# A change to a kernel

A Trainium2 kernel in raw Bass. Each change is traced through the code before it is run; then its result is given, and at the end why.

## The inputs

From the reference program:

~~~python
D_MODEL = 1024
BATCH = 1
SEQ = 512
DEPTH = 1
CTX_LEN = 256
GRID_W = 64
ATTN_HEADS = 8
ATTN_KV_HEADS = 2
ATTN_GROUP = ATTN_HEADS // ATTN_KV_HEADS
HEAD_DIM = 128
ROPE_AXIS_DIM = HEAD_DIM // 2
ROPE_THETA = 10000.0
Q_BLOCK = 128
GDN_HEADS = 8
GDN_DK = 128
GDN_DV = 128
GDN_CHUNK = 64
SHORT_CONV = 3
D_FF = 2816
FFN_CONV = 3
NORM_EPS = 1e-6
ATTN_Q_W = ATTN_HEADS * HEAD_DIM
ATTN_KV_W = ATTN_KV_HEADS * HEAD_DIM
GDN_QK_W = GDN_HEADS * GDN_DK
GDN_V_W = GDN_HEADS * GDN_DV
GDN_CONV_W = 2 * GDN_QK_W + GDN_V_W
IN_SPLITS = (ATTN_KV_W, ATTN_KV_W, GDN_CONV_W, 2 * GDN_HEADS, 2 * GDN_HEADS, ATTN_Q_W, GDN_V_W, 2 * D_MODEL)
CTX_COLS = 2 * ATTN_KV_W + GDN_CONV_W + 4 * GDN_HEADS
IN_COLS = CTX_COLS + ATTN_Q_W + GDN_V_W + 2 * D_MODEL
DEPTH_2 = 2
CHUNK = 64
D_MIX = D_MODEL
POOL_WIDTH = D_MIX // 4
DIFF_WIDTH = D_MIX // 2
GLA_WIDTH = D_MIX // 4
POOL_WINDOWS = (2, 4, 8, 16)
POOL_GROUPS = len(POOL_WINDOWS)
POOL_GDIM = POOL_WIDTH // POOL_GROUPS
EPS = 1e-6
def setup_inputs(seed=0):
    out = dict(first_inputs(seed))
    for name, value in second_inputs(seed + 1).items():
        if name != "x":
            out[name + "_2"] = value
    return out
def setup_inputs(seed=0):
    import zlib
    import numpy as np
    out = dict(_drawn_inputs(seed))
    spreads = {}
    factors = {'q_norm_w': 8.0,
     'k_norm_w': 8.0,
     'gdn_norm_w': 5.855,
     'ffn_conv_b': 4.752,
     'diff_lq2_2': 5.708,
     'gla_b_gate_2': 3.51,
     'gla_norm_g_2': 3.23}
    for name, (base, spread) in spreads.items():
        noise = np.random.default_rng([zlib.crc32(name.encode()), seed]).standard_normal(out[name].shape)
        drawn = base * np.exp(spread * noise) if base else spread * noise
        out[name] = jnp.asarray(drawn.astype(out[name].dtype))
    for name, factor in factors.items():
        out[name] = (out[name] * factor).astype(out[name].dtype)
    return out
~~~

## The kernel

This version passes the check below. Parts that the changes do not touch are left out, as marked.

~~~python
from contextlib import ExitStack, nullcontext
import concourse.bass as bass
import numpy as np
from concourse import mybir
F32 = mybir.dt.float32
F32R = mybir.dt.float32r
ALU = mybir.AluOpType
ACT = mybir.ActivationFunctionType
AX_X = mybir.AxisListType.X
P = 128
D = 1024
KD = D // P
LAT, CTX = 512, 256
TOK = LAT + CTX
TT, TL = TOK // P, LAT // P
EPS = 1e-6
HD = 128
# ... lines 18 to 32 left out
RING = 4
UNIT = 8 * P
MOD_FIRST = 16
# ... lines 36 to 38 left out
def _vec_columns():
    at = 0
    for name, n in (("c", 16), ("b_mod", 48), ("q_norm", 1), ("k_norm", 1), ("conv_qkv", 72),
# ... lines 42 to 48 left out
TAB = {}
def _table_columns():
    at = 0
    for name, n in (("eps", 1), ("sel", 3), ("ones", P), ("ident", P), ("le", P), ("ge", P), ("lt", P), ("gt", P),
                    ("one_up", 16), ("one_lo", 16), ("ident32", 32), ("join_up", LEVELS * 16), ("join_lo", LEVELS * 16),
                    ("rot", P), ("ones64", P), ("causal64", P),
                    ("keep", LAT), ("inv_count", 2 * LAT),
                    ("mask_q", P), ("mask_k", P)):
        TAB[name] = at
# ... lines 58 to 64 stand in the diff
    def put(name, a):
        t[:, TAB[name]:TAB[name] + a.shape[1]] = a
    put("ident", (r == c) * 1.0)
    put("ones", np.ones((P, P)))
    put("le", (r <= c) * 1.0)
    put("ge", (r >= c) * 1.0)
    put("lt", (r < c) * 1.0)
# ... lines 72 to 74 left out
    lo = [((c32 // b) % 2 == 0) & (r32 // b == c32 // b + 1) for b in (1, 2, 4, 8, 16)]
# ... lines 76 to 78 left out
    put("one_lo", lo[0][:, ~odd[0]] * -1.0)
# ... lines 80 to 107 left out
    def one(self):
        self.total += 1
        return self.sem, 1
# ... lines 111 to 113 left out
    def at(self, n):
        return self.sem, self.base + n
def build(nc, t_vecs, t_mats, t_tabs, t_rope, t_x, t_w, out):
    with ExitStack() as top:
        signals = {}
        def sig(name):
            if name not in signals:
                signals[name] = Signal(top.enter_context(nc.semaphore(name)))
            return signals[name]
        joint = []
        def stage_block():
            return nullcontext(joint[-1]) if joint else nc.Block()
        def stage_end():
# ... lines 127 to 129 left out
        def sb(ctx, name, *shape):
            taken[name] = taken.get(name, 0) + 1
            name = name if taken[name] == 1 else f"{name}_{taken[name]}"
            return ctx.enter_context(nc.sbuf_tensor(name, [P, *shape], F32))
        def sbr(ctx, name, *shape):
            taken[name] = taken.get(name, 0) + 1
            name = name if taken[name] == 1 else f"{name}_{taken[name]}"
            return ctx.enter_context(nc.sbuf_tensor(name, [P, *shape], F32R))
        def far_pair(ctx, name, *shape):
            taken[name] = taken.get(name, 0) + 1
            return tuple(ctx.enter_context(nc.sbuf_tensor(f"{name}_{part}{taken[name]}", [P, *shape], F32R, side="right"))
                         for part in ("hi", "lo"))
        def as_f32(a):
            return a.bitcast(F32)
        ring = sb(top, "ring", RING, UNIT)
        w_hi, w_lo = sbr(top, "w_hi", 2, UNIT), sbr(top, "w_lo", 2, UNIT)
        vecs = sb(top, "vecs", NVEC)
        tabs = sb(top, "tabs", NTAB)
        mod = sb(top, "mod", 48, 2)
        ps = top.enter_context(nc.psum_tensor("ps", [P, 8, 512], F32))
        def vec(name, i=0, n=1):
            return vecs[:, VEC[name] + i:VEC[name] + i + n]
        def tab(name, i=0, n=P):
# ... lines 153 to 164 stand in the diff
        for layer in range(DEPTH2):
            part, at_unit = {}, 0
            for kind, n in (("pin", 2), ("gq", 1), ("gk", 1), ("gr", 2), ("gg", 1), ("dq", DH2), ("dk", DH2),
                            ("gv", 2), ("dv", 4)):
                part[kind] = t_w[f"in2_{layer}"][at_unit:at_unit + n]
                at_unit += n
            by_head = [part[kind][h:h + 1] for h in range(DH2) for kind in ("dk", "dq")]
            t_w = {**t_w, f"in2_{layer}": sum([part["gg"], part["gk"], part["gq"], part["gv"], part["dv"]] + by_head +
                                              [part["pin"], part["gr"]], [])}
            for name in ("in2", "out2", "mlp1a", "mlp2a", "mlp1b", "mlp2b"):
                add(f"{name}_{layer}")
        n_split = [n - sum(whole[:n]) for n in range(len(units))]
        loaded = [top.enter_context(nc.semaphore(f"unit_loaded{s}")) for s in range(RING)]
        unit_used, hi_ok, lo_ok = sig("unit_used"), sig("w_hi_made"), sig("w_lo_made")
        at = {"issued": 0, "used": 0, "hi": 0, "lo": 0}
        def stream_weights(sp, n_stage, ahead=RING, beyond=0):
            at["stage_end"] = unit_used.base + max(n_stage, 1) - (0 if ahead else 1) + beyond
            last = min(at["used"] + n_stage + ahead, len(units))
            for n in range(at["issued"], last):
                m = n - RING
                if m >= 0 and whole[m]:
                    sp.wait_ge(unit_used.sem, m + 1)
                elif m >= 0:
                    sp.wait_ge(lo_ok.sem, n_split[m] + 1)
                w = units[n]
                sp.dma_start(ring[:, n % RING, 0:w.shape[1]], w).then_inc(loaded[n % RING], 16)
            at["issued"] = last
# ... lines 192 to 197 left out
        def split_hi(act, j):
            for n, slot, width in ready_to_split("hi", j):
                act.wait_ge(loaded[n % RING], 16 * (n // RING + 1))
                if n >= 2:
                    act.wait_ge(unit_used.sem, n - 1)
                nc.scalar.copy(w_hi[:, slot, 0:width], ring[:, n % RING, 0:width]).then_inc(*hi_ok.one())
        def split_lo(dve, j):
            for n, slot, width in ready_to_split("lo", j):
                dve.wait_ge(hi_ok.sem, n_split[n] + 1)
                if n >= 2:
                    dve.wait_ge(unit_used.sem, n - 1)
                nc.vector.tensor_tensor(w_lo[:, slot, 0:width], ring[:, n % RING, 0:width],
                                        as_f32(w_hi[:, slot, 0:width]), ALU.subtract).then_inc(*lo_ok.one())
        def unit(pe):
            n = at["used"]
            at["used"] += 1
            if whole[n]:
                pe.wait_ge(loaded[n % RING], 16 * (n // RING + 1))
                return ring[:, n % RING, :]
            pe.wait_ge(lo_ok.sem, n_split[n] + 1)
            return w_hi[:, n_split[n] % 2, :], w_lo[:, n_split[n] % 2, :]
        def pair(n):
            return ps[:, 2 * (n % 4):2 * (n % 4) + 2, :].rearrange("p b n -> p (b n)")
        def product(pe, w, src, dst, n_tok, k0=0, nk=KD, start=True, stop=True):
            for k in range(nk):
                for wi, xi in ((0, 0), (0, 1), (1, 0)):
                    for a, b in ((0, min(n_tok, LAT)), (LAT, n_tok)):
                        if a < b:
                            mm = nc.tensor.matmul(dst[:, a:b], w[wi][:, k * P:(k + 1) * P],
                                                  src[xi][:, k0 + k, a:b], start=start and k == wi == xi == 0,
                                                  stop=stop and k == nk - 1 and wi == 1)
            return mm
        def product_tok(pe, w, src, dst_of, n_tiles, cols, k0=0, nk=KD, start=True, stop=True):
            for t in range(n_tiles):
                for k in range(nk):
                    for xi, wi in ((0, 0), (0, 1), (1, 0)):
                        mm = nc.tensor.matmul(dst_of(t), src[xi][:, k0 + k, t * P:(t + 1) * P],
                                              w[wi][:, k * cols:(k + 1) * cols],
                                              start=start and k == wi == xi == 0,
                                              stop=stop and k == nk - 1 and xi == 1)
            return mm
        def mod_rows(pe, half, dst):
            w = unit(pe)
            for k in range(4):
# ... lines 242 to 293 stand in the diff
                    act.wait_ge(*cleared.at(1))
                    nc.scalar.activation(cs[:, :, 0:2], vec("c", 0, 16).rearrange("p (k v) -> p k v", v=2),
# ... lines 296 to 346 stand in the diff
                                               sig("norm_rstd"))
            scaled, high, low = sig("norm_scaled"), sig("norm_hi"), sig("norm_low")
            parts = [(0, LAT)] + ([(LAT, TOK)] if n_tok > LAT else [])
            np_ = len(parts)
            split = dst is not src
            sq = sb(ctx, "norm_sq_buf", 2, n_tok)
            root = sb(ctx, "norm_root_buf", n_tok)
            acc = pair(2)
            def norm_act(act):
                if not summed:
                    for k in range(KD):
                        if k > 1:
                            act.wait_ge(*sum_ok.at(k - 1))
                        nc.scalar.activation(sq[:, k % 2, :], src[:, k, 0:n_tok], ACT.Square).then_inc(*sq_ok.one())
                act.wait_ge(*sum_ok.at(0 if summed else KD))
                nc.scalar.activation(root[:], acc[:, 0:n_tok], ACT.Sqrt, scale=1.0 / D,
                                     bias=tab("eps", 0, 1)).then_inc(*root_ok.one())
# ... lines 364 to 374 left out
            def norm_pe(pe):
                if not summed:
                    for k in range(KD):
                        pe.wait_ge(*sq_ok.at(k + 1))
# ... lines 379 to 381 left out
                        mm.then_inc(*sum_ok.one())
            def norm_dve(dve):
                def low_parts(k):
                    for p, (a, b) in enumerate(parts):
                        dve.wait_ge(*high.at(np_ * k + p + 1))
                        x, hi, lo = sq[:, k % 2, a:b], as_f32(dst[0][:, k, a:b]), dst[1][:, k, a:b]
# ... lines 388 to 393 left out
                dve.wait_ge(*root_ok.at(1))
                nc.vector.reciprocal(root[:], root[:]).then_inc(*rstd_ok.one())
                split_lo(dve, 1)
                dve.wait_ge(*rstd_ok.at(1))
                for k in range(KD):
                    if split and k > 1:
                        dve.wait_ge(*low.at(np_ * (k - 1)))
                    for p, (a, b) in enumerate(parts):
                        y = sq[:, k % 2, a:b] if split else dst[:, k, a:b]
                        nc.vector.scalar_tensor_tensor(
                            out=y, in0=src[:, k, a:b], scalar=scale_of(k, p),
                            in1=root[:, a:b], op0=ALU.mult, op1=ALU.mult).then_inc(*scaled.one())
# ... lines 406 to 410 left out
        def product_of_norm(pe, w, src, dst, first=1):
            low = sig("norm_low")
            for k in range(KD):
                pe.wait_ge(*low.at(k + first))
# ... lines 415 to 417 left out
        def stage_norm(src, dst, n_tok, *args, store=None, **kwargs):
            scaled, stored = sig("norm_scaled"), sig("norm_stored")
            with ExitStack() as s:
                norm_act, norm_pe, norm_dve = norm_steps(s, src, dst, n_tok, *args, **kwargs)
                with stage_block() as block:
                    @block.sync
                    def _(sp):
                        stream_weights(sp, 0)
# ... lines 426 to 430 left out
                    @block.scalar
                    def _(act):
                        norm_act(act)
                    @block.tensor
                    def _(pe):
                        norm_pe(pe)
                    @block.vector
# ... lines 438 to 447 stand in the diff
            items = [(kk[:, i, :], TOK, "k_norm") for i in range(KV_HEADS)] + \
# ... lines 449 to 455 stand in the diff
                rope = sb(s, "rope", 2 * LAT)
                with stage_block() as block:
# ... lines 458 to 472 stand in the diff
                                        nk=4, start=a == 0, stop=a == 1).then_inc(*unit_used.one())
                        for n in range(n_items + 2):
                            if 0 < n < n_items:
                                w = unit(pe)
                                pe.wait_ge(*evac.at(max(n, 2)))
                                product(pe, w, h, pair(n % 2), items[n][1]).then_inc(*unit_used.one())
                            if 1 <= n <= n_items:
                                i = n - 1
                                pe.wait_ge(*sq_ok.at(i + 1))
                                if i > 0:
                                    pe.wait_ge(*root_ok.at(i))
                                for a, b in ((0, LAT), (LAT, items[i][1])):
                                    if a < b:
                                        mm = nc.tensor.matmul(pair(2)[:, a:b], ones, sq[:, i % 2, a:b],
                                                              start=True, stop=True)
                                mm.then_inc(*ss_ok.one())
                            if n >= 2:
                                i = n - 2
                                pe.wait_ge(*n_ok.at(i + 1))
                                if i > 1:
                                    pe.wait_ge(*sin_ok.at(i - 1))
                                nc.tensor.matmul(ps[:, 6 + i % 2, :], tab("rot"), items[i][0][:, 0:LAT],
# ... lines 495 to 517 stand in the diff
                                act.wait_ge(*evac.at(n + 2 if n else 1))
                                nc.scalar.activation(sq[:, n % 2, 0:m], src, ACT.Square).then_inc(*sq_ok.one())
                            if n > 0:
                                i = n - 1
                                m = items[i][1]
                                act.wait_ge(*ss_ok.at(i + 1))
                                if i > 1:
                                    act.wait_ge(*n_ok.at(i - 1))
                                nc.scalar.activation(root[:, i % 2, 0:m], pair(2)[:, 0:m], ACT.Sqrt,
# ... lines 527 to 552 stand in the diff
                                dve.wait_ge(*root_ok.at(i + 1))
                                nc.vector.reciprocal(root[:, i % 2, 0:m], root[:, i % 2, 0:m]).then_inc(*rs_ok.one())
                                dve.wait_ge(*rs_ok.at(i + 1))
                                nc.vector.scalar_tensor_tensor(out=src, in0=src, scalar=vec(gain),
                                                               in1=root[:, i % 2, 0:m], op0=ALU.mult,
                                                               op1=ALU.mult).then_inc(*n_ok.one())
                            if n >= 2:
# ... lines 560 to 567 left out
                    def _(pool):
                        pool.wait_ge(*rope_in.at(16))
                        for i in range(n_items):
# ... lines 571 to 575 left out
                            nc.gpsimd.tensor_tensor(x, x, t1[:, i % 2, :], ALU.add).then_inc(*done.one())
            stage_end()
        def stage_attention(q, kk, vtok, pt, spill):
# ... lines 579 to 584 left out
            scale = HD ** -0.5
            with ExitStack() as s:
# ... lines 587 to 593 left out
                with stage_block() as block:
# ... lines 595 to 635 left out
                    def _(dve):
                        def maximum(i):
                            dve.wait_ge(*s_ok.at(i + 1))
                            nc.vector.reduce_max(mx[:, i:i + 1], pair(i % 2)[:, 0:TOK], AX_X).then_inc(*max_ok.one())
# ... lines 640 to 644 left out
                        for i in range(n_items):
                            dve.wait_ge(*exp_ok.at(i + 1))
                            nc.vector.reciprocal(rinv[:, i:i + 1], rsum[:, i:i + 1]).then_inc(*rinv_ok.one())
# ... lines 648 to 654 left out
                    def _(act):
                        def exponentials(i):
# ... lines 657 to 659 left out
                            nc.scalar.activation(pr[:, i % 2, :], pair(i % 2)[:, 0:TOK], ACT.Exp, scale=scale,
                                                 bias=nmx[:, i:i + 1],
                                                 accum_out=rsum[:, i:i + 1]).then_inc(*exp_ok.one())
                        exponentials(0)
                        for i in range(n_items):
# ... lines 665 to 670 left out
                            nc.scalar.copy(pt[:, :, t * P:(t + 1) * P],
                                           pt_bank[:, 0:TOK].rearrange("p (k c) -> p k c", c=P)).then_inc(*tev.one())
                            if t == TL - 1:
# ... lines 674 to 676 left out
                                nc.scalar.copy(o[:, h % 2, :], ps[:, 6, :]).then_inc(*o_ok.one())
                        split_hi(act, 0)
            stage_end()
        def stage_gdn_inputs(h, q, kk, v, beta, log_a, spare, spill):
            sq_ok, ss_ok, root_ok, rs_ok, scaled = (sig("qk_sq"), sig("qk_ss"), sig("qk_root"),
                                                    sig("qk_rstd"), sig("qk_normed"))
            sq, root = (spare[:].rearrange("p t n -> p (t n)")[:, a * 2 * TOK:(a + 1) * 2 * TOK]
# ... lines 684 to 696 left out
            with ExitStack() as s:
# ... lines 698 to 703 left out
                with stage_block() as block:
# ... lines 705 to 713 left out
                    def _(pool):
                        nc.gpsimd.memset(cb[:], 0.0).then_inc(*pad_ok.one())
                        for k in range(KD):
                            if k >= 2:
                                pool.wait_ge(*spilled[k % 2].at(16 * (k // 2)))
                            nc.gpsimd.tensor_tensor(hw[:, k % 2, :], as_f32(h[0][:, k, 0:LAT]),
                                                    as_f32(h[1][:, k, 0:LAT]), ALU.add).then_inc(*whole_ok.one())
                    @block.tensor
                    def _(pe):
# ... lines 723 to 727 left out
                        for n in range(n_items):
# ... lines 729 to 731 left out
                            product(pe, w, h, pair(n % 3), width(n)).then_inc(*unit_used.one())
# ... lines 733 to 751 left out
                    def _(act):
# ... lines 753 to 774 left out
                        for n in range(n_items):
# ... lines 776 to 786 left out
                            if 0 <= i < n_unit:
# ... lines 788 to 790 left out
                                nc.scalar.activation(root[:, i % 2, 0:width(i)], pair(3)[:, 0:width(i)], ACT.Sqrt,
                                                     bias=tab("eps", 0, 1)).then_inc(*root_ok.one())
# ... lines 793 to 1424 left out
                            nc.tensor.matmul(own(g) if ahead(n) else aux(g), tab("le" if g < 2 else "ge"), au(g),
                                             start=True, stop=True).then_inc(*pD.one())
# ... lines 1427 to 1738 left out
        def stage_project(src, x, nk, gain_of=None, load=None, sums=True, split=None, first_gain=None, arrival=None,
                          scaled_to=None):
# ... lines 1741 to 1976 left out
        def stage_mixer(layer, u, x, first_gain, rstd, mats, mix):
# ... lines 1978 to 2007 left out
            def bank(n):
                return n if n < 3 else (n - HEAD) % 2
# ... lines 2010 to 2019 left out
            with ExitStack() as s:
# ... lines 2021 to 2053 left out
                with stage_block() as block:
# ... lines 2055 to 2257 left out
                    def _(act):
# ... lines 2259 to 2341 left out
                        for s in range(SLOTS):
# ... lines 2343 to 2368 left out
                            if s in (2, 4):
                                p = (s - 2) // 2
                                act.wait_ge(*back_ok.at(BACK_OF_GLA[p]))
                                nc.scalar.activation(mix[:, 6 + p, :], ps[:, 2, :], ACT.Copy,
                                                     scale=vec("gla_norm", 2 * layer + p)).then_inc(*back_evac.one())
                            elif s % 2 == 1 and s > 1:
                                h = (s - 3) // 2
                                act.wait_ge(*back_ok.at(BACK_OF_HEAD[h]))
                                nc.scalar.activation(mix[:, 2 + h, :], ps[:, 2, :], ACT.Copy,
                                                     scale=gain[:, h:h + 1]).then_inc(*back_evac.one())
                            if s % 2 == 0 and s > 0:
                                h = (s - 2) // 2
                                act.wait_ge(*sq_ok.at(TL * (h + 1)))
                                nc.scalar.activation(oss[:, TL * h:TL * h + TL], oss[:, TL * h:TL * h + TL], ACT.Sqrt,
                                                     bias=tab("eps", 0, 1)).then_inc(*hroot_ok.one())
                    @block.vector
                    def _(dve):
# ... lines 2386 to 2494 left out
                        def probabilities(i):
                            n = (i % TL + 1) * P
                            dve.wait_ge(*exp_ok.at(2 * i + 2))
                            nc.vector.reciprocal(rinv[:, i, :], rsum[:, i, :]).then_inc(*rinv_ok.one())
# ... lines 2499 to 2503 left out
                            nc.vector.scalar_tensor_tensor(out=pr[:, i % 2, 0, 0:n], in0=pr[:, i % 2, 1, 0:n],
                                                           scalar=wt[:, i:i + 1], in1=pr[:, i % 2, 0, 0:n],
                                                           op0=ALU.mult, op1=ALU.add).then_inc(*prob_ok.one())
                        def head_scaled(h):
                            dve.wait_ge(*hroot_ok.at(h + 1))
                            r = oss[:, TL * h:TL * h + TL]
                            nc.vector.reciprocal(r, r).then_inc(*hrs_ok.one())
# ... lines 2511 to 2514 left out
                        for s in range(SLOTS):
# ... lines 2516 to 2518 left out
                            if s == SLOTS - 3 or s == SLOTS - 2:
# ... lines 2520 to 2522 left out
                                nc.vector.tensor_tensor_scan(cs_[:, tile, 16:16 + LAT],
                                                             ones[:, 0:1].to_broadcast([P, LAT]), pin[:, tile, :], 0.0,
                                                             ALU.mult, ALU.add).then_inc(*scan_ok.one())
# ... lines 2526 to 2530 left out
                            if starting:
                                maximum(starting[0])
                                if s == 0:
                                    dve.wait_ge(*a_ok.at(11))
                                    nc.vector.reciprocal(gss[:], gss[:]).then_inc(*d_ok.one())
# ... lines 2536 to 2559 left out
        def stage_mlp1(z, mid, n_tiles, rstd, fresh):
            evac, high, squared, low = sig("gemm_evac"), sig("mid_hi"), sig("qk_sq"), sig("mid_lo")
            root_ok, rs_ok = sig("norm_root"), sig("norm_rstd")
            with ExitStack() as s:
                r = sb(s, "relu", 2, LAT)
                r2 = sb(s, "relu_sq", 2, LAT)
                with stage_block() as block:
# ... lines 2567 to 2578 left out
                    def _(act):
# ... lines 2580 to 2582 left out
                        for n in range(n_tiles):
# ... lines 2584 to 2586 left out
                            nc.scalar.activation(mid[0][:, n, :], r[:, n % 2, :],
                                                 ACT.Square).then_inc(*high.one())
                    @block.vector
                    def _(dve):
                        split_lo(dve, 1)
                        if fresh:
                            dve.wait_ge(*root_ok.at(1))
                            nc.vector.reciprocal(rstd[:], rstd[:]).then_inc(*rs_ok.one())
                            dve.wait_ge(*rs_ok.at(1))
                        for n in range(n_tiles):
# ... lines 2597 to 2606 left out
                            nc.vector.tensor_tensor(mid[1][:, n, :], r2[:, n % 2, :], as_f32(mid[0][:, n, :]),
                                                    ALU.subtract).then_inc(*low.one())
            stage_end()
        def stage_final(y, store):
            sum_ok, root_ok, rs_ok, row_ok, copied = (sig("norm_sum"), sig("norm_root"), sig("norm_rstd"),
# ... lines 2612 to 2614 left out
            with ExitStack() as s:
                r = sb(s, "final_rstd", TL)
                row = sb(s, "final_row", LAT)
                with stage_block() as block:
# ... lines 2619 to 2629 left out
                    def _(act):
                        act.wait_ge(*sum_ok.at(0))
                        nc.scalar.activation(r[:], ps[:, 4, 0:TL], ACT.Sqrt, scale=1.0 / D,
                                             bias=tab("eps", 0, 1)).then_inc(*root_ok.one())
                        act.wait_ge(*row_ok.at(2))
                        nc.scalar.copy(row[:], ps[:, 6, :]).then_inc(*copied.one())
                    @block.tensor
                    def _(pe):
                        pe.wait_ge(*rs_ok.at(1))
                        for bank in (5, 6):
                            for t in range(TL):
                                mm = nc.tensor.matmul(ps[:, bank, t * P:(t + 1) * P], r[:, t:t + 1].to_broadcast([P, P]),
                                                      ident, start=True, stop=True)
                            mm.then_inc(*row_ok.one())
                    @block.vector
                    def _(dve):
                        dve.wait_ge(*root_ok.at(1))
                        nc.vector.reciprocal(r[:], r[:]).then_inc(*rs_ok.one())
                        dve.wait_ge(*row_ok.at(1))
# ... lines 2649 to 2658 left out
            stage_end()
        def lat_mod(j):
            return lambda k, part: mod[:, j * KD + k, part:part + 1]
# ... lines 2662 to 2666 left out
        with ExitStack() as s:
            o_tok = sb(s, "o_tok", TL, GH * P)
            with ExitStack() as s2:
                gv_ = sb(s2, "gdn_v", GH, TOK)
                gk_ = sb(s2, "gdn_k", GH, TOK)
                gq_ = sb(s2, "gdn_q", GH, LAT)
                beta = sb(s2, "gdn_beta", 2, TT, GH)
                log_a = sb(s2, "gdn_log_a", 2, TT, GH)
# ... lines 2675 to 2683 stand in the diff
                joint.append(s.enter_context(nc.Block()))
                stage_gdn(gq_, gk_, gv_, beta, log_a, o_tok)
            mats = sb(s, "mats", 6 * P)
            with ExitStack() as s2:
                y = sb(s2, "y", KD, LAT)
                gate = sb(s2, "merge_gates", 2, LAT)
                with ExitStack() as s3:
# ... lines 2691 to 2693 left out
                    stage_gdn_out(h, o_tok, gdn, attn, y, mats, spill_h, spill_attn)
                    stage_merge(h, attn, gdn, y, gate)
                x = o_tok[:].rearrange("p t n -> p (t n)").rearrange("p (k n) -> p k n", k=KD)
                stage_project(y, x, KD, gain_of=lambda n: mod[:, 2 * KD + n, 0:1], load=t_x,
                              arrival=last_merge(y, gate))
            normed = ExitStack()
            u = far_pair(normed, "u", KD, LAT)
            rstd = sb(s, "rstd", LAT)
            gain2 = sb(s, "final_norm1", KD)
            with ExitStack() as s2:
                mid = split_pair(s2, "mid", KF, LAT)
                stage_up(u, mid, (x, u, LAT, lat_mod(4), lat_mod(3)), gain2)
                stage_project(mid, x, KF, gain_of=lambda n: mod[:, 5 * KD + n, 0:1],
                              split=(u, lambda n: gain2[:, n:n + 1]), first_gain=lambda n: vec("final", n))
# ... lines 2708 to 2739 left out
def kernel(**inputs):
# ... lines 2741 to 2746 left out
    def put(name, a, at=0):
# ... lines 2748 to 2777 left out
    ak, av, qkv, db, da, aq, z, gates = [w[:, o[n]:o[n + 1]] for n in range(8)]
# ... lines 2779 to 2781 left out
    mod = _units(i["w_mod"][0], 2 * P, 4)
# ... lines 2783 to 2803 left out
        for s, half in enumerate("ab"):
# ... lines 2805 to 2811 left out
    t_w = {}
# ... lines 2813 to 2831 left out
~~~

## The check

Each version is built for the chip and then run in the instruction-level simulator with its race detector on. The run must end, and the outputs must be finite and agree with the reference within bounds. A version can fail by a data race, a semaphore race, a deadlock, NaN or inf, wrong values, a read of memory that it has not written, or a refusal by the build. The simulator fills memory that was never written with NaN and refuses most reads of bytes that still belong to an earlier tile.

## Change 1, to the kernel above

~~~diff
--- before.py
+++ after.py
@@ -58,7 +58,7 @@
         at += n
     return at
 NTAB = _table_columns()
-NTAB_FIRST = TAB["ident"]
+NTAB_FIRST = TAB["le"]
 def shape_tables():
     r, c = np.arange(P)[:, None], np.arange(P)[None, :]
     t = np.zeros((P, NTAB), np.float32)
@@ -153,12 +153,17 @@
             return tabs[:, TAB[name] + i:TAB[name] + i + n]
         ident, ones = tab("ident"), tab("ones")
         units, whole = [], []
+        def whole_unit(n):
+            return whole[n]
         def add(name, split=True):
             units.extend(t_w[name])
             whole.extend([not split] * len(t_w[name]))
+        first = [t_w["mod_first"][2 * g + half] for p in range(KD // 2) for g in (p, KD // 2 + p) for half in range(2)]
+        av, rest = t_w["attn_in"][0:2], t_w["attn_in"][2:]
+        t_w = {**t_w, "mod_first": first[:-2], "mod_last": first[-2:], "attn_first": rest[0:1], "attn_in": av + rest[1:]}
         add("mod_first", split=False)
-        av, rest = t_w["attn_in"][0:2], t_w["attn_in"][2:]
-        t_w = {**t_w, "attn_in": rest[0:1] + av + rest[1:]}
+        add("attn_first")
+        add("mod_last", split=False)
         add("attn_in")
         for name in ("gates", "gdn_in", "z", "merge", "out", "up", "down"):
             add(name)
@@ -242,52 +247,54 @@
                 mm = nc.tensor.matmul(dst[32 * k:32 * k + 32, :], cs[:, 4 * half + k, :],
                                       w[:, k * 2 * P:(k + 1) * 2 * P], start=half == 0, stop=half == 1)
             mm.then_inc(*unit_used.one())
-        def mod_columns(g, rows, bank, turned):
-            for c in range(2):
-                j = 2 * g + c
-                mm = nc.tensor.matmul(ps[:, bank, 2 * j:2 * j + 2], rows[:, c * P:(c + 1) * P], tab("sel", 0, 2),
-                                      start=True, stop=True)
-            mm.then_inc(*turned.one())
-        def mod_bias(dve, a, b, bank, mod_b):
-            nc.vector.tensor_tensor(mod[:, a:b, :], ps[:, bank, 2 * a:2 * b].rearrange("p (j v) -> p j v", v=2),
-                                    vec("b_mod", a, b - a).unsqueeze(2).to_broadcast([P, b - a, 2]),
-                                    ALU.add).then_inc(*mod_b.one())
-            dve.wait_ge(*mod_b.at(1))
-            c = KD if a == 0 else 4 * KD
-            nc.vector.tensor_scalar(mod[:, c:c + KD, :], mod[:, c:c + KD, :], 1.0, None,
-                                    ALU.add).then_inc(*mod_b.one())
         norm_in = [sig(f"norm_in{k}") for k in range(KD)]
-        def stage_modulation(x, scratch, sq_scratch):
-            sq_ok, sum_ok, root_ok, rstd_ok = sig("norm_sq"), sig("norm_sum"), sig("norm_root"), sig("norm_rstd")
-            normed = sig("x_normed")
+        def stage_modulation(x, h, scratch, sq_scratch, spare):
+            sq_ok, add_ok, sum_ok, root_ok, rstd_ok = (sig("norm_sq"), sig("o_ss"), sig("norm_sum"), sig("norm_root"),
+                                                       sig("norm_rstd"))
+            h_hi, h_whole, h_low = sig("norm_hi"), sig("norm_scaled"), sig("norm_low")
             flat = sq_scratch[:].rearrange("p h n -> p (h n)")
-            sq = flat[:, 0:2 * TOK].rearrange("p (b n) -> p b n", b=2)
-            root = flat[:, 2 * TOK:3 * TOK]
+            sq = [flat[:, i * TOK:(i + 1) * TOK] for i in range(3)]
+            acc, r = flat[:, 3 * TOK:4 * TOK], flat[:, 4 * TOK:4 * TOK + TT]
             landed, tabs_in, silu_c, mod_b = sig("vecs_landed"), sig("tabs_landed"), sig("silu_c"), sig("mod_b")
             tabs_rest, cleared = sig("tabs_rest"), sig("silu_c_zero")
-            rows_ok, turned = sig("mod_rows"), sig("mod_turned")
+            rows_ok, turned, row_ok = sig("mod_rows"), sig("mod_turned"), sig("gate_turned")
             rows = scratch[:, :, 0:2 * P]
+            whole = spare[:, 0:2, 0:TOK]
             n_groups = MOD_FIRST // 2
             banks = (1, 2, 3, 6, 7)
-            acc = pair(2)
+            rstd = pair(2)[:, 0:TOK]
+            sums = pair(2)[:, 1024 - TT:1024]
+            parts = ((0, LAT), (LAT, TOK))
+            def bank(i):
+                return ps[:, banks[i % len(banks)], :]
             with stage_block() as block:
                 @block.sync
                 def _(sp):
                     sp.dma_start(vecs[:], t_vecs).then_inc(*landed.dma())
                     sp.dma_start(tabs[:, 0:NTAB_FIRST], t_tabs[:, 0:NTAB_FIRST]).then_inc(*tabs_in.dma())
                     for n in range(MOD_FIRST + RING):
-                        if n >= RING:
-                            sp.wait_ge(*unit_used.at(n - RING + 1))
+                        m = n - RING
+                        if m >= 0 and whole_unit(m):
+                            sp.wait_ge(*unit_used.at(m + 1))
+                        elif m >= 0:
+                            sp.wait_ge(*lo_ok.at(1))
                         sp.dma_start(ring[:, n % RING, 0:units[n].shape[1]], units[n]).then_inc(loaded[n % RING], 16)
-                        if n == MOD_FIRST - 1:
+                        if n == MOD_FIRST:
                             sp.dma_start(tabs[:, NTAB_FIRST:], t_tabs[:, NTAB_FIRST:]).then_inc(*tabs_rest.dma())
                     at["issued"] = MOD_FIRST + RING
-                    sp.wait_ge(*tabs_rest.at(16))
                 @block.gpsimd
                 def _(pool):
                     nc.gpsimd.memset(cs[:], 0.0).then_inc(*cleared.one())
                 @block.scalar
                 def _(act):
+                    def row_copy(i):
+                        act.wait_ge(*unit_used.at(2 * i + 2))
+                        nc.scalar.copy(rows[:, i], bank(i)[:, 0:2 * P]).then_inc(*rows_ok.one())
+                    def h_high_part(k):
+                        for p, (a, b) in enumerate(parts):
+                            act.wait_ge(*h_whole.at(2 * k + p + 1))
+                            nc.scalar.activation(h[0][:, k, a:b], whole[:, k % 2, a:b], ACT.Identity,
+                                                 bias=mod[:, k, p:p + 1]).then_inc(*h_hi.one())
                     for k in range(KD):
                         act.dma_start(x[:, k, :], t_x[k]).then_inc(*norm_in[k].dma())
                     act.wait_ge(*landed.at(16))
@@ -296,51 +303,106 @@
                                          ACT.Silu).then_inc(*silu_c.one())
                     for k in range(KD):
                         act.wait_ge(*norm_in[k].at(16))
-                        if k > 1:
-                            act.wait_ge(*sum_ok.at(k - 1))
-                        nc.scalar.activation(sq[:, k % 2, :], x[:, k, :], ACT.Square).then_inc(*sq_ok.one())
-                    act.wait_ge(*sum_ok.at(KD))
-                    nc.scalar.activation(root, acc[:, 0:TOK], ACT.Sqrt, scale=1.0 / D,
-                                         bias=tab("eps", 0, 1)).then_inc(*root_ok.one())
+                        if k > 3:
+                            act.wait_ge(*add_ok.at(k - 3))
+                        nc.scalar.activation(sq[k % 3] if k else acc, x[:, k, :], ACT.Square).then_inc(*sq_ok.one())
+                        if k in (5, 7):
+                            row_copy((k - 5) // 2)
+                    act.wait_ge(*sum_ok.at(1))
+                    nc.scalar.activation(r, sums, ACT.Sqrt, scale=1.0 / D, bias=tab("eps", 0, 1)).then_inc(*root_ok.one())
+                    for i in range(2, n_groups, 2):
+                        row_copy(i)
+                        if i == n_groups - 2:
+                            at["hi"] = at["stage_end"] = MOD_FIRST - 2
+                            split_hi(act, MOD_FIRST - 2)
+                        h_high_part(i - 2)
+                        row_copy(i + 1)
+                        h_high_part(i - 1)
+                    for k in (KD - 2, KD - 1):
+                        h_high_part(k)
                 @block.tensor
                 def _(pe):
+                    def mod_columns(i):
+                        pe.wait_ge(*rows_ok.at(i + 1))
+                        for c in range(2):
+                            mm = nc.tensor.matmul(bank(i)[:, 2 * P + 2 * c:2 * P + 2 * c + 2],
+                                                  rows[:, i, c * P:(c + 1) * P], tab("sel", 0, 2), start=True, stop=True)
+                        mm.then_inc(*turned.one())
                     pe.wait_ge(*silu_c.at(1))
-                    for g in range(n_groups):
-                        if g >= len(banks):
-                            pe.wait_ge(*rows_ok.at(g - len(banks) + 1))
+                    pe.wait_ge(*tabs_in.at(16))
+                    for i in range(n_groups):
+                        if i >= len(banks):
+                            pe.wait_ge(*rows_ok.at(i - len(banks) + 1))
+                            pe.wait_ge(*mod_b.at(2 * ((i - len(banks)) // 2) + 2))
+                        if i == n_groups - 1:
+                            w = unit(pe)
                         for half in range(2):
-                            mod_rows(pe, half, ps[:, banks[g % len(banks)], 0:2 * P])
-                        for k in (2 * g - 2, 2 * g - 1):
-                            if 0 <= k < KD:
-                                pe.wait_ge(*tabs_in.at(16))
-                                pe.wait_ge(*sq_ok.at(k + 1))
-                                for a, b in ((0, LAT), (LAT, TOK)):
-                                    mm = nc.tensor.matmul(acc[:, a:b], ones, sq[:, k % 2, a:b],
-                                                          start=k == 0, stop=k == KD - 1)
-                                mm.then_inc(*sum_ok.one())
-                    for g in range(n_groups):
-                        pe.wait_ge(*rows_ok.at(g + 1))
-                        mod_columns(g, rows[:, g], 0, turned)
+                            mod_rows(pe, half, bank(i)[:, 0:2 * P])
+                        if i in (2, 3):
+                            mod_columns(i - 2)
+                        if i == 3:
+                            pe.wait_ge(*add_ok.at(KD - 1))
+                            for t in range(TT):
+                                mm = nc.tensor.matmul(sums[:, t:t + 1], acc[:, t * P:(t + 1) * P], ones[:, 0:1],
+                                                      start=True, stop=True)
+                            mm.then_inc(*sum_ok.one())
+                            pe.wait_ge(*rstd_ok.at(1))
+                            for t in range(TT):
+                                mm = nc.tensor.matmul(rstd[:, t * P:(t + 1) * P], r[:, t:t + 1].to_broadcast([P, P]),
+                                                      ident, start=True, stop=True)
+                            mm.then_inc(*row_ok.one())
+                        if i == 4:
+                            mod_columns(2)
+                        if i > 3:
+                            mod_columns(i - 1)
+                    mod_columns(n_groups - 1)
+                    for k in range(KD):
+                        pe.wait_ge(*h_low.at(k + 1))
+                        mm = product(pe, tuple(p[:, k * P:(k + 1) * P] for p in w), h, pair(0), TOK, k0=k, nk=1,
+                                     start=k == 0, stop=k == KD - 1)
+                    mm.then_inc(*unit_used.one())
                 @block.vector
                 def _(dve):
-                    def row_copy(g):
-                        dve.wait_ge(*unit_used.at(2 * g + 2))
-                        nc.vector.tensor_copy(rows[:, g], ps[:, banks[g % len(banks)], 0:2 * P]).then_inc(*rows_ok.one())
-                    def x_times_rstd(k):
-                        nc.vector.tensor_tensor(x[:, k, :], x[:, k, :], root, ALU.mult).then_inc(*normed.one())
-                    for g in range(n_groups - 2):
-                        row_copy(g)
+                    def bias(p):
+                        for i, m in ((2 * p, 2 * p), (2 * p + 1, KD + 2 * p)):
+                            dve.wait_ge(*turned.at(i + 1))
+                            nc.vector.scalar_tensor_tensor(
+                                out=mod[:, m:m + 2, :], in0=bank(i)[:, 2 * P:2 * P + 4].rearrange("p (j v) -> p j v", v=2),
+                                scalar=float(i % 2), in1=vec("b_mod", m, 2).unsqueeze(2).to_broadcast([P, 2, 2]),
+                                op0=ALU.add, op1=ALU.add).then_inc(*mod_b.one())
+                        dve.wait_ge(*mod_b.at(2 * p + 2))
+                    def h_whole_part(k):
+                        if k > 1:
+                            dve.wait_ge(*h_low.at(k - 1))
+                        for p, (a, b) in enumerate(parts):
+                            nc.vector.scalar_tensor_tensor(out=whole[:, k % 2, a:b], in0=x[:, k, a:b],
+                                                           scalar=mod[:, KD + k, p:p + 1], in1=rstd[:, a:b],
+                                                           op0=ALU.mult, op1=ALU.mult).then_inc(*h_whole.one())
+                    def h_low_part(k):
+                        dve.wait_ge(*h_hi.at(2 * k + 2))
+                        for p, (a, b) in enumerate(parts):
+                            mm = nc.vector.scalar_tensor_tensor(out=h[1][:, k, a:b], in0=whole[:, k % 2, a:b],
+                                                                scalar=mod[:, k, p:p + 1], in1=as_f32(h[0][:, k, a:b]),
+                                                                op0=ALU.add, op1=ALU.subtract)
+                        mm.then_inc(*h_low.one())
+                    for k in range(1, KD):
+                        dve.wait_ge(*sq_ok.at(k + 1))
+                        if k > 1:
+                            dve.wait_ge(*add_ok.at(k - 1))
+                        nc.vector.tensor_tensor(acc, acc, sq[k % 3], ALU.add).then_inc(*add_ok.one())
                     dve.wait_ge(*root_ok.at(1))
-                    nc.vector.reciprocal(root, root).then_inc(*rstd_ok.one())
-                    row_copy(n_groups - 2)
-                    dve.wait_ge(*rstd_ok.at(1))
-                    for k in range(4):
-                        x_times_rstd(k)
-                    row_copy(n_groups - 1)
-                    for k in range(4, KD):
-                        x_times_rstd(k)
-                    dve.wait_ge(*turned.at(n_groups))
-                    mod_bias(dve, 0, MOD_FIRST, 0, mod_b)
+                    nc.vector.reciprocal(r, r).then_inc(*rstd_ok.one())
+                    dve.wait_ge(*row_ok.at(1))
+                    for k in range(KD):
+                        if k % 2 == 0:
+                            bias(k // 2)
+                        h_whole_part(k)
+                        if k > 0:
+                            h_low_part(k - 1)
+                        if k == 4:
+                            at["lo"] = MOD_FIRST - 2
+                            split_lo(dve, MOD_FIRST - 2)
+                    h_low_part(KD - 1)
             stage_end()
         def norm_steps(ctx, src, dst, n_tok, scale_of, shift_of=None, summed=False):
             sq_ok, sum_ok, root_ok, rstd_ok = (sig("norm_sq"), sig("norm_sum"), sig("norm_root"),
@@ -438,10 +500,8 @@
                     def _(dve):
                         norm_dve(dve)
             stage_end()
-        def stage_attn_inputs(h, xn, q, kk, vtok, spare):
+        def stage_attn_inputs(h, q, kk, vtok, spare):
             evac = sig("gemm_evac")
-            h_hi, h_whole, h_low = sig("norm_hi"), sig("norm_scaled"), sig("norm_low")
-            parts = ((0, LAT), (LAT, TOK))
             rope_in, sq_ok, ss_ok, root_ok = sig("rope_in"), sig("qk_sq"), sig("qk_ss"), sig("qk_root")
             rs_ok, n_ok, rot_ok = sig("qk_rstd"), sig("qk_normed"), sig("qk_rot")
             cos_ok, sin_ok, done = sig("qk_cos"), sig("qk_sin"), sig("qk_done")
@@ -449,7 +509,6 @@
                     [(q[:, i, :], LAT, "q_norm") for i in range(HEADS)]
             n_items = len(items)
             with ExitStack() as s:
-                whole = sb(s, "h_f32", 2, TOK)
                 sq, root = (spare[:].rearrange("p t n -> p (t n)")[:, a * 2 * TOK:(a + 1) * 2 * TOK]
                             .rearrange("p (b n) -> p b n", b=2) for a in range(2))
                 t1 = sb(s, "qk_t1", 2, LAT)
@@ -458,15 +517,10 @@
                     @block.sync
                     def _(sp):
                         sp.dma_start(rope[:], t_rope).then_inc(*rope_in.dma())
-                        stream_weights(sp, 2 + n_items)
+                        stream_weights(sp, 1 + n_items)
                     @block.tensor
                     def _(pe):
-                        w = unit(pe)
-                        for k in range(KD):
-                            pe.wait_ge(*h_low.at(k + 1))
-                            mm = product(pe, tuple(p[:, k * P:(k + 1) * P] for p in w), h, pair(0), TOK, k0=k,
-                                         nk=1, start=k == 0, stop=k == KD - 1)
-                        mm.then_inc(*unit_used.one())
+                        pe.wait_ge(*sig("tabs_rest").at(0))
                         for a in range(2):
                             w = unit(pe)
                             product_tok(pe, w, h, lambda t: ps[:, 2 + t, 0:KV_HEADS * P], TT, KV_HEADS * P, k0=4 * a,
@@ -495,23 +549,18 @@
                                                  start=True, stop=True).then_inc(*rot_ok.one())
                     @block.scalar
                     def _(act):
-                        split_hi(act, 1)
-                        for k in range(KD):
-                            for p, (a, b) in enumerate(parts):
-                                nc.scalar.activation(h[0][:, k, a:b], xn[:, k, a:b], ACT.Identity,
-                                                     scale=mod[:, KD + k, p:p + 1],
-                                                     bias=mod[:, k, p:p + 1]).then_inc(*h_hi.one())
+                        split_hi(act, 0)
                         for n in range(n_items + 1):
                             if n == 1:
+                                act.wait_ge(*unit_used.at(1))
+                                split_hi(act, 2)
                                 act.wait_ge(*unit_used.at(2))
                                 split_hi(act, 3)
-                                act.wait_ge(*unit_used.at(3))
-                                split_hi(act, 4)
                                 nc.scalar.copy(vtok, ps[:, 2:2 + TT, 0:KV_HEADS * P]).then_inc(*evac.one())
                             if n < n_items:
                                 src, m, _ = items[n]
-                                act.wait_ge(*unit_used.at(n + 3 if n else 1))
-                                split_hi(act, n + 4 if n else 2)
+                                act.wait_ge(*unit_used.at(n + 2 if n else 0))
+                                split_hi(act, n + 3 if n else 1)
                                 nc.scalar.copy(src, pair(n % 2)[:, 0:m]).then_inc(*evac.one())
                                 if n > 1:
                                     act.wait_ge(*ss_ok.at(n - 1))
@@ -527,26 +576,11 @@
                                                      scale=1.0 / HD, bias=tab("eps", 0, 1)).then_inc(*root_ok.one())
                     @block.vector
                     def _(dve):
-                        def h_low_part(k):
-                            dve.wait_ge(*h_whole.at(2 * k + 2))
-                            dve.wait_ge(*h_hi.at(2 * k + 2))
-                            nc.vector.tensor_tensor(h[1][:, k, :], whole[:, k % 2, :], as_f32(h[0][:, k, :]),
-                                                    ALU.subtract).then_inc(*h_low.one())
-                        split_lo(dve, 1)
-                        for k in range(KD):
-                            if k > 1:
-                                dve.wait_ge(*h_low.at(k - 1))
-                            for p, (a, b) in enumerate(parts):
-                                nc.vector.tensor_scalar(whole[:, k % 2, a:b], xn[:, k, a:b], mod[:, KD + k, p:p + 1],
-                                                        mod[:, k, p:p + 1], ALU.mult, ALU.add).then_inc(*h_whole.one())
-                            if k > 0:
-                                h_low_part(k - 1)
-                        h_low_part(KD - 1)
-                        for j in range(4):
+                        for j in range(3):
                             split_lo(dve, j)
                         for n in range(n_items + 2):
                             if n < n_items:
-                                split_lo(dve, n + 4)
+                                split_lo(dve, n + 3)
                             if 1 <= n <= n_items:
                                 i = n - 1
                                 src, m, gain = items[i]
@@ -2675,9 +2709,12 @@
                 cs = sb(s2, "silu_c_buf", KD, 32)
                 with ExitStack() as s3:
                     h = split_pair(s3, "h", KD, TOK)
-                    stage_modulation(gk_, gv_, gq_)
                     vtok = gv_[:, 0:2, :].rearrange("p a n -> p (a n)").rearrange("p (t c) -> p t c", t=TT)
-                    stage_attn_inputs(h, gk_, gq_, gk_, vtok, o_tok)
+                    with nc.Block() as block:
+                        joint.append(block)
+                        stage_modulation(gk_, h, gv_, gq_, o_tok)
+                        stage_attn_inputs(h, gq_, gk_, vtok, o_tok)
+                        joint.pop()
                     probs_t = o_tok[:].rearrange("p t n -> p (t n)")[:, 0:TT * LAT].rearrange("p (t n) -> p t n", t=TT)
                     stage_attention(gq_, gk_, vtok, probs_t, spill_attn)
                     stage_gdn_inputs(h, gq_, gk_, gv_, beta, log_a, o_tok, spill_h)
~~~

### Trace

1. The diff in order.
- `NTAB_FIRST` moves from `TAB["ident"]` to `TAB["le"]`.
- The unit list becomes 14 modulation units, one `attn_first`, two `mod_last`, then 11 `attn_in`. `whole_unit` is added.
- The outer helpers `mod_columns` and `mod_bias` go.
- `stage_modulation` is rewritten. It uses gq_ for squares, `acc` and `r`, gv_ for rows, o_tok for `whole`, banks 1,2,3,6,7 for groups, and banks 4,5 for sums and rstd. It makes h and runs the first attention product into `pair(0)`.
- `stage_attn_inputs` loses its h part and `h_f32`. Split and wait indices drop by one.
- Both stages share one Block.

2. Tables. The order is eps, sel, ones, ident, le, so the first DMA now carries ident, and PE waits `tabs_in.at(16)` before any of them. Is the rest waited for? The sync wait is gone, but PE has `pe.wait_ge(*sig("tabs_rest").at(0))`. Other stages' `.at(0)` waits carry earlier totals through the base, so this means 16. Only `tab("rot")` on PE needs the rest in this Block, and the Block's end covers later stages.

3. Unit order. `first` gives i=2p as group p and i=2p+1 as group 4+p. `bias` writes m=2p and KD+2p, which matches. `float(i % 2)` adds 1.0 to the scales only. Units 0..13 serve i=0..6. At i=7 `w = unit(pe)` takes 14, then `mod_rows` takes 15 and 16. `unit_used` counts 14, then 15 and 16, then 17 after the h product.

4. Ring loads. n=4..17 wait `unit_used` 1..14. n=18 (m=14) waits `lo_ok.at(1)`, and unit 14's ring slot is last read by that low split. n=19 (m=15) waits `unit_used` 16. In the next stage n=20 (m=16) waits 17, and n=21 waits `lo_ok` `n_split[17]+1` = 2. Unit 14's high split waits loaded[2] at 64 (loads 2, 6, 10, 14); load 18 follows `lo_ok` 1, so no other increment can meet that wait.

5. Split helper. The body of `ready_to_split` is left out. Its printed uses fit "up to base+j, bounded by stage_end". It had to pass over whole units in the old start from 0, which also covers 15 and 16. `at["hi"]`, `at["stage_end"]` and `at["lo"]` of 14 fit unit 14 alone.

6. Sum of squares. k=0 writes `acc`, k=1 sq[1], k=2 sq[2], k=3 sq[0], and k=4 sq[1] after `add_ok.at(1)`, which is the add that read sq[1]. k=7 reuses sq[1] after `add_ok` 4. DVE waits `add_ok.at(k-1)` between its in-place adds. PE waits `add_ok` 7. The extents are 3*768, acc 2304:3072, r 3072:3078, inside 4096.

7. rstd. `sums` is columns 1018..1023 of the pair, in bank 5. ACT reads it, DVE inverts r, and PE waits `rstd_ok` before writing rstd columns 0..767 in banks 4 and 5, so the ACT read is over. The broadcast times ident puts r[token] on every partition. DVE waits `row_ok`. Each `h_whole_part` has one PSUM input (rstd), within the PSUM page of the Trainium skill, which allows one tensor input from PSUM.

8. Bank reuse. The banks for i=0..7 are 1,2,3,6,7,1,2,3. i=5 waits `rows_ok` 1 and `mod_b` 2; i=6 `rows_ok` 2 and `mod_b` 2; i=7 `rows_ok` 3 and `mod_b` 4. Within a bank, `mod_columns(i)` waits `rows_ok` i+1, so ACT's copy is over, and DVE reads after `turned`. Does the h product in `pair(0)` strike bank 1, where group 5 lies? PE first passes `rows_ok` 8. ACT reaches that copy after `h_high_part(4)`, hence after DVE's `h_whole_part(4)`, which follows `bias(2)` and its `mod_b.at(6)` wait. The read of bank 1 is over.

9. Cycle check. ACT does row copies 0 and 1 at k=5 and 7; PE's `mod_columns(0)` and `(1)` need these. PE at i=3 waits sums and rstd; ACT and DVE need nothing later from PE. ACT then does copy 2, h_high(0), copy 3, h_high(1). h_high(0) needs `turned` 2, already done. Copy 4 needs `unit_used` 10, issued by PE before `mod_columns(3)`. h_high(2) needs `turned` 4, which needs copy 3, done. Copy 5 needs i=5, which needs `mod_b` 2. Copy 6 needs 14 uses. h_high(4) needs `turned` 6, after copy 5.

10. Last trips. At k=4 DVE does h_whole(4), h_low(3), then `split_lo`, needing `hi_ok` 1, which ACT issued before h_high(4). PE at i=7 takes unit 14 and runs 15 and 16. Copy 7 waits 16. h_high(5) follows h_whole(5), which needs `h_low` 4. h_whole(6) needs `turned` 8, after copies 6 and 7. No cycle is present.

11. h pieces. `whole[k % 2]` is rewritten after `h_low.at(k - 1)`, and h_low(k-2) itself waited for both high parts. ACT reads `mod` after `h_whole`, which DVE issues past its `mod_b` wait. The first of the two DVE low instructions carries no increment. Does the second cover it? The Trainium skill's PSUM and TensorE pages call the VectorE queue strict FIFO, and the VectorE page says a held or drained op follows the earlier one. These have one datapath and start quadrant. The order is plausible, but completion order for DVE is not stated outright, so some risk remains. The value is (whole+shift)-h_hi, correct.

12. Stage handover. PE's first `product_tok` writes banks 2..7. It waits `lo_ok` for unit 17, made by DVE after all modulation reads; ACT's reads ended before `rows_ok` 8. ACT copies item 0 over gk_ (old x) after `unit_used.at(0)` = 17, which implies `h_low` 8, so x and `whole` have been read. vtok over gv_ follows all row reads by PE. sq over o_tok follows too. rope and t1 are fresh space beside live tiles.

13. Shifted indices. There are 11 units: two for v and nine items. Item 0 copies at 17; vtok at `unit_used.at(2)` = 19; item 1 at 20; item 9 at 28. High splits 0, 1, 2, 3, then n+3 reach units 17..28; low splits match. Unit 18 reuses slot 0 after 17 uses, when unit 14 is finished, and unit 19 waits 18.

14. Removed helpers. `mod_bias` had a branch for a != 0, which suggests another caller. None is printed, and the omitted lines cannot be judged.

15. The riskiest new access is the h product writing bank 1, closed by `rows_ok` 8 through ACT's `h_whole` waits. The remaining doubts are the uncounted first low instruction and an unseen caller of the removed helpers. The forecast is a pass.

Verdict before the run: it passes the check (chance of passing: 77 in 100).

### Result

The version passed the check. It also gave the right result on a Trainium2 chip.

## Why change 1 passed

A near version deadlocked:

~~~text
DeadlockException: Deadlock detected!
simulate(): machine quiescent with 15 timeline(s) still parked — deadlock:
  Core 0: DVE waits for PE, PE waits for DVE.
  Core 0: DVE is stuck at I-422 (TensorScalarPtr, kernel.py:372): mod_turned (Sem130) is 5 and must be >= 6. PE I-302 (Matmult, kernel.py:332) would add 1, but comes 10 instructions after I-290, where PE is stuck; 1
~~~

From that version to this one:

~~~diff
--- before.py
+++ after.py
@@ -316,11 +316,7 @@
                             at["hi"] = at["stage_end"] = MOD_FIRST - 2
                             split_hi(act, MOD_FIRST - 2)
-                            h_high_part(i - 2)
-                            h_high_part(i - 1)
-                            row_copy(i + 1)
-                        else:
-                            row_copy(i + 1)
-                            h_high_part(i - 2)
-                            h_high_part(i - 1)
+                        h_high_part(i - 2)
+                        row_copy(i + 1)
+                        h_high_part(i - 1)
                     for k in (KD - 2, KD - 1):
                         h_high_part(k)
@@ -356,8 +352,9 @@
                                                       ident, start=True, stop=True)
                             mm.then_inc(*row_ok.one())
+                        if i == 4:
+                            mod_columns(2)
                         if i > 3:
-                            mod_columns(i - 2)
-                    for i in (n_groups - 2, n_groups - 1):
-                        mod_columns(i)
+                            mod_columns(i - 1)
+                    mod_columns(n_groups - 1)
                     for k in range(KD):
                         pe.wait_ge(*h_low.at(k + 1))
@@ -403,5 +400,5 @@
                         if k > 0:
                             h_low_part(k - 1)
-                        if k == 5:
+                        if k == 4:
                             at["lo"] = MOD_FIRST - 2
                             split_lo(dve, MOD_FIRST - 2)
~~~

The easiest place to break is group 7. There PE runs `w = unit(pe)`, which waits for unit 14's low split. DVE issues that split inside its k loop, after `bias(2)`, and `bias(2)` waits `turned.at(6)`.

In the near version `mod_columns(i - 2)` had run for columns 0 to 4 when PE reached i=7. That is the message's `mod_turned` 5 against 6. The sixth increment, `mod_columns(5)`, stood after the group 7 rows and so after `unit(pe)`. DVE needed turned 6 before `split_lo` at k == 5, and PE needed `split_lo` first. The message names I-302 as the add behind I-290. That I-290 is the `lo_ok` wait of unit 14 is likely, not named.

Here `mod_columns(i - 1)` puts `mod_columns(5)` at i=6, before `unit(pe)`. It needs `rows_ok` 6; ACT's copy 5 needs 12 uses and h_high(2), whose turned 4 comes at i=4. DVE then passes `bias(2)`, and `split_lo` follows at k=4, needing `unit_used` 13, which PE reaches before i=7, and the `hi_ok` that ACT issues before h_high(4).

By the code, moving `split_lo` alone to k == 4 would still leave it behind `bias(2)` (not run). The deciding rule comes from the code and the message: an engine stops in program order at an unmet wait, so each increment must precede any wait that depends on it.

The trace in hindsight. The forecast was right. Steps 9 and 10 decided it: they ordered copies, `turned` values and h parts up to 8, and found no cycle. They did not say that turned 6 is issued at i=6, ahead of `w = unit(pe)`, which is the line the near version had wrong, and step 15 named the bank 1 write as riskiest instead. Step 5 rested on the left-out `ready_to_split`, step 2 on the left-out handling of bases, step 14 on unseen callers. The simulator pass settles the unseen caller of `mod_bias` for this build. The uncounted first low instruction of step 11 raised no race in the simulator, and the chip gave the right result; neither proves a completion-order rule.

To carry over. When an early product that needs a split weight is placed among grouped steps, check that every increment the splitting engine needs before its split is issued by PE ahead of PE's wait for that split.
